# A change to a kernel

A Trainium2 kernel in Tile. Each change is traced through the code before it is run; then its result is given, and at the end why.

## The inputs

From the reference program:

~~~python
D_MODEL = 1024
BATCH = 1
SEQ = 512
DEPTH = 2
GRID_W = 64
CTX_LEN = 256
HEAD_DIM = 64
BRANCH_W = D_MODEL // 2
MIX_W = 2 * BRANCH_W
NA_HEADS = BRANCH_W // HEAD_DIM
NA_WIN_ROWS = 8
NA_WIN_COLS = 16
GQA_HEADS = BRANCH_W // HEAD_DIM
GQA_KV_HEADS = 2
GQA_GROUP = GQA_HEADS // GQA_KV_HEADS
GQA_KV_W = GQA_KV_HEADS * HEAD_DIM
ROPE_THETA = 10000.0
ROPE_FREQS = HEAD_DIM // 4
Q_BLOCK = 128
RWKV_HEADS = BRANCH_W // HEAD_DIM
DECAY_LORA = 32
ICLR_LORA = 32
HY_WIDTH = BRANCH_W
HY_ORDER = 2
HY_POS_BANDS = 16
HY_POS_DIM = 1 + 2 * HY_POS_BANDS
HY_FILTER_HIDDEN = 64
HY_DECAY_TARGET = 1e-2
HY_FAST_DECAY_PCT = 0.3
HY_SLOW_DECAY_PCT = 1.5
NORM_EPS = 1e-6
RWKV_GN_EPS = 64e-5
N_ATTN_LAYERS = (DEPTH + 1) // 2
N_REC_LAYERS = DEPTH // 2
ATTN_SPLITS = (BRANCH_W, BRANCH_W, BRANCH_W, BRANCH_W, BRANCH_W, GQA_KV_W, GQA_KV_W, BRANCH_W)
ATTN_IN = 6 * BRANCH_W + 2 * GQA_KV_W
RWKV_SHIFT_W = 3 * BRANCH_W + 2 * DECAY_LORA + 2 * ICLR_LORA
DEPTH_2 = 1
N_MEM = 256
def setup_inputs(seed=0):
    out = dict(first_inputs(seed))
    for name, value in second_inputs(seed + 1).items():
        if name != "x":
            out[name + "_2"] = value
    return out
def setup_inputs(seed=0):
    import zlib
    import numpy as np
    out = dict(_drawn_inputs(seed))
    spreads = {}
    factors = {'gqa_q_gain': 5.488,
     'gqa_k_gain': 5.287,
     'rwkv_gn_w': 3.266,
     'rwkv_gn_b': 2.762,
     'ffn1_pre_norm_2': 3.41,
     'ffn1_post_norm_2': 4.354,
     'cmp_pos_k_2': 64.0,
     'dn_out_norm_2': 35.923,
     'mem_norm_2': 8.0,
     'mix_post_norm_2': 10.984,
     'ffn2_pre_norm_2': 19.877,
     'ffn2_post_norm_2': 34.564,
     'cmp_pos_v_2': 8.0,
     'cmp_k_w1_2': 7.744,
     'cmp_k_w2_2': 7.523,
     'cmp_v_w1_2': 2.852,
     'rel_bias_2': 6.023}
    for name, (base, spread) in spreads.items():
        noise = np.random.default_rng([zlib.crc32(name.encode()), seed]).standard_normal(out[name].shape)
        drawn = base * np.exp(spread * noise) if base else spread * noise
        out[name] = jnp.asarray(drawn.astype(out[name].dtype))
    for name, factor in factors.items():
        out[name] = (out[name] * factor).astype(out[name].dtype)
    return out
~~~

## The kernel

This version passes the check below. Parts that the changes do not touch are left out, as marked.

~~~python
import itertools
import math
from contextlib import ExitStack, contextmanager
import numpy as np
import concourse.bass as bass
import concourse.tile as tile
from concourse import mybir
F32 = mybir.dt.float32
F32R = mybir.dt.float32r
AF = mybir.ActivationFunctionType
OP = mybir.AluOpType
AX = mybir.AxisListType
PSUM = bass.MemoryType.PSUM
D = 1024
S = 512
CTX = 256
# ... lines 17 to 23 left out
        self.tiles = tiles
# ... lines 25 to 30 left out
        self.tiles = tiles
# ... lines 32 to 38 left out
class Base:
    def __init__(self, tc, es):
        self.tc, self.nc = tc, tc.nc
        nc = self.nc
        P = lambda **kw: es.enter_context(tc.tile_pool(**kw))
        self.const = P(name="const", bufs=1)
        self.small = P(name="small", bufs=4)
        self.ident = self.const.tile([128, 128], F32, name="ident")
        nc.gpsimd.memset(self.ident, 0.0)
        nc.gpsimd.affine_select(self.ident, self.ident, pattern=[[-1, 128]],
                                compare_op=OP.not_equal, fill=1.0, base=0,
                                channel_multiplier=1)
# ... lines 51 to 53 left out
    def weights(self, raw=3, hi=2, lo=2, side="left", size=1024, eng=None):
        P = lambda **kw: self.tc.tile_pool(side=side, **kw)
# ... lines 56 to 64 left out
    def psum(self, cols=512, tag="mm", parts=128):
        pool = getattr(self, tag)
        return pool.tile([parts, cols], F32, name=tag, padded_shape=[128, 512])
# ... lines 68 to 86 left out
    def rstd(self, ss, n, eps, scale=1.0):
# ... lines 88 to 153 left out
class Norm:
# ... lines 155 to 160 left out
    def scale(self, i, x):
# ... lines 162 to 169 left out
def ffn(b, norm, x, w_gate, w_up, w_down, post, done_cb):
    nc, tc = b.nc, b.tc
    FF = 2816
    with ExitStack() as es:
        P = lambda **kw: es.enter_context(tc.tile_pool(**kw))
# ... lines 175 to 239 left out
class Adaln:
# ... lines 241 to 246 left out
        nc.scalar.activation(th, ccols, AF.Tanh, scale=0.5)
# ... lines 248 to 262 left out
        row = pool.tile([128, 512], F32, name="xt", bufs=2)
        nc.vector.tensor_copy(row, p)
        return row
    def modulation(self, pool, place, gcol, A, B, tags, halves=(0, 1)):
        b, nc = self.b, self.b.nc
        for n in [n for h in halves for n in (h, 2 + h)]:
# ... lines 269 to 272 left out
            pv = p.rearrange("p (q j) -> p j q", j=2)
            bv = self.bcol[:, None, 4 * n:4 * n + 4].to_broadcast([128, 2, 4])
            qs = slice(4 * (n % 2), 4 * (n % 2) + 4)
# ... lines 276 to 300 left out
class Softmax:
    def __init__(self, b, work, tags=("mm", "tr"), bufs=3):
        self.b, self.work, self.tags, self.bufs = b, work, tags, bufs
    def probs(self, q, pieces, total, ri=None):
# ... lines 305 to 313 left out
        for j, (k, bias) in enumerate(pieces):
# ... lines 315 to 323 left out
            if bias is None:
# ... lines 325 to 328 left out
                src.append((p, off, m))
            else:
                cut = lambda a: a.rearrange("p (x k) -> p x k", k=bias.shape[2])
                nc.vector.tensor_tensor_reduce(cut(s[:, off:off + m]), cut(p), bias, 1.0, NEG, OP.add, OP.max, mx[:, j:j + 1])
                src.append((s[:, off:off + m], off, m))
# ... lines 334 to 346 left out
    def transpose(self, p, dst, nk):
        b, nc = self.b, self.b.nc
        g = 0
        turn = 0
        while g < nk:
            m = min(3 if nk == 6 else 4, nk - g)
            t = b.psum(m * 128, self.tags[1])
            for j in range(m):
                nc.tensor.transpose(t[:, j * 128:j * 128 + 128], p[:, (g + j) * 128:(g + j) * 128 + 128], b.ident)
            tv = t.rearrange("p (a b) -> p a b", a=m)
            if turn % 2:
                nc.vector.tensor_copy(dst[:, g:g + m], tv)
            else:
                nc.scalar.activation(dst[:, g:g + m], tv, AF.Copy)
            turn += 1
            g += m
# ... lines 363 to 371 left out
def gemm_T(b, w, c0, ncols, hh, hl, segs, evac, first=False, mid=None, pre=None, step=256):
    KT = hh.shape[1]
    todo = []
    for c in range(0, ncols, step):
        n = min(step, ncols - c)
        nj = n // 128
        ps = {}
# ... lines 379 to 388 left out
        def part(kb, wb, s, o, t, ps=ps, nj=nj):
# ... lines 390 to 398 left out
        if mid:
# ... lines 400 to 404 left out
            todo.append((c, nj, ps, half))
            continue
        for kb in range(0, KT // q, 2):
            wb = [block(x, c, n) for x in range(kb, min(kb + 2, KT // q))]
            if first and c == 0:
# ... lines 410 to 421 left out
    for c, nj, ps, half in todo:
# ... lines 423 to 445 left out
        ps = []
# ... lines 447 to 457 left out
def silu2(b, work, dst, p):
# ... lines 459 to 461 left out
    nc.scalar.activation(th, p, AF.Tanh, scale=0.5)
    if dst is None:
        dst = th
    nc.vector.scalar_tensor_tensor(dst, th, 1.0, p, op0=OP.add, op1=OP.mult)
    return dst
def attn_layer(b, I, A, B, gates, modulate, consts, open_x, fill_a, fill_b):
    nc, tc = b.nc, b.tc
    T = S + CTX
# ... lines 470 to 485 left out
    def put(dst, f):
        def evac(j, ps):
            for s, (o, t, _) in enumerate(segs):
                f(dst[:, j, o:o + t], ps[s])
        return evac
    with b.banks(mm=4, tr=2, ac=2), tc.tile_pool(name="attn_h", bufs=1, side="right") as hp, \
# ... lines 492 to 499 left out
        def half(h):
            for k in range(4 * h, 4 * h + 4):
                for s, (o, t, _) in enumerate(segs):
                    x, ts = xT[h][:, k % 4, o:o + t], slice(o, o + t)
                    m, a = A[:, s, k:k + 1], B[:, s, k:k + 1]
                    nc.scalar.activation(hh[:, k, ts], x, AF.Identity, scale=m, bias=a)
                    nc.vector.tensor_scalar(x, x, m, a, op0=OP.mult, op1=OP.add)
                    nc.vector.tensor_sub(hl[:, k, ts], x, hh[:, k, ts].bitcast(F32))
        modulate(work, place, ("tr", "tr"), 0)
        pre = [b.wblock(w_in[0:512, c:c + 256], 4, 256, parts=places[c // 256]) for c in (0, 256)]
        half(0)
        modulate(work, place, ("tr", "tr"), 1)
        def queries(j, ps):
            d = qaT[:, j]
            by = lambda x, how: x.rearrange(f"p ({how}) -> p r b c", b=4, c=16)
            nc.scalar.activation(by(d[:, 0:S], "b c r"), by(ps[0], "r b c"), AF.Copy, scale=0.125)
            nc.scalar.activation(d[:, S:T], ps[1], AF.Copy, scale=0.125)
# ... lines 517 to 531 left out
        for j in range(2):
            for cs in range(2):
                g = gain[:, j + 2 * cs]
                nc.vector.tensor_tensor(rope[:, j, cs], rope[:, j, cs], g[:, None, :].to_broadcast([128, 4, 64]), op=OP.mult)
        gemm_T(b, w_in, 512, 512, hh, hl, segs, put(kaT, lambda d, p: nc.scalar.activation(d, p, AF.Copy)))
        def values(j, ps):
            v = vT[:, j]
            grid = lambda x: x.rearrange("p (r c) -> p r c", c=64)
            by = lambda x: grid(x)[:, :, 8:56].rearrange("p r (g c) -> p g r c", c=8)
            nc.scalar.activation(v[:, 128:512].rearrange("p (g r c) -> p g r c", g=6, r=8), by(ps[0]), AF.Copy)
# ... lines 542 to 544 left out
        def turn_v(j):
            v = vT[:, j]
            for i, n in ((0, 4), (4, 2)):
                p = b.psum(n * 128, "tr")
                for m in range(n):
                    nc.tensor.transpose(p[:, m * 128:m * 128 + 128], v[:, (i + m) * 128:(i + m) * 128 + 128], b.ident)
# ... lines 551 to 557 left out
        def qk(c, i, p):
# ... lines 559 to 571 left out
            nc.vector.tensor_tensor(hv(q), hv(q), r[:, :, None].to_broadcast([128, nh, 64]), op=OP.mult)
# ... lines 573 to 576 left out
            else:
                yo = y[:, 0:2].bitcast(F32)
                ex = lambda a: a[:, :, None, :].to_broadcast([128, nh, 2, 64])
            if i < 4:
                qs = q.rearrange("p (h a s f) -> p h a s f", h=nh, a=2, s=2)
                ts = t.rearrange("p (h a s f) -> p h a s f", h=nh, a=2, s=2)
                sn = rope[:, j, 1, i].rearrange("p (a s f) -> p a s f", a=2, s=2)
                for s in range(2):
                    nc.vector.tensor_tensor(ts[:, :, :, s], qs[:, :, :, 1 - s],
                                            sn[:, None, :, s].to_broadcast([128, nh, 2, 16]), op=OP.mult)
                nc.vector.tensor_tensor(y1, y1, rope[:, j, 0, i][:, None, :].to_broadcast([128, nh, 64]), op=OP.mult)
                nc.vector.tensor_tensor(yo, ex(y1), ex(hv(t)), op=OP.add)
            else:
                nc.vector.tensor_tensor(yo, ex(hv(q)), ex(gain[:, j][:, None, :].to_broadcast([128, nh, 64])), op=OP.mult)
# ... lines 591 to 593 left out
            todo.append((c, i, y))
            if c:
                turn(*todo.pop(0))
        def turn(c, i, y):
            n = 4 if c < 2 else 2
            tp = b.psum(n * 128, "tr")
            for m in range(n):
                nc.tensor.transpose(tp[:, m * 128:m * 128 + 128], y[:, m].bitcast(F32).rearrange("p h d -> p (h d)"), b.ident)
# ... lines 602 to 618 left out
    def open_o():
        op = PL(name="attn_o", bufs=1)
        o_hi.append(op.tile([128, 4, T], F32R, name="oh"))
        o_lo.append(op.tile([128, 4, T], F32R, name="ol"))
    open_o()
    def attend(sm, pr, qT, kT, v, g2, okt):
        for qg in range(3):
            lat = qg < 2
            nk = 6 if lat else 2
            kt0 = 0 if lat else 4
            pT = sm.work.tile([128, 2, nk, 256], F32, name="pT", padded_shape=[128, 2, 6, 256])
            ri = sm.work.tile([128, 2, 2], F32, name="ri2")
            for p in range(2):
                keys = lambda a, e: [k[:, a:e] for k in kT(p)]
                for i in range(2):
                    t = qg * 2 + i
                    q = qT(p)[:, t * 128:t * 128 + 128]
                    pp = sm.probs(q, [(keys(0 if lat else 512, 768), None)], nk * 128, ri[:, i, p:p + 1])
# ... lines 637 to 643 left out
    def gated(sm, o, ri, g2, hi, lo):
        rp = b.psum(256, sm.tags[1])
        rb = sm.work.tile([128, 4, 64], F32, name="ot")
        nc.gpsimd.tensor_scalar(rb, ri.rearrange("q i p -> q (i p)")[:, :, None].to_broadcast([128, 4, 64]), 1.0, 0.0,
                                op0=OP.mult, op1=OP.add)
        for i in range(2):
            nc.tensor.transpose(rp[:, i * 128:i * 128 + 128],
                                rb[:, 2 * i:2 * i + 2].rearrange("q p d -> q (p d)"), b.ident)
# ... lines 652 to 656 left out
    def attend_na(sm, pr, E):
# ... lines 658 to 696 left out
        for qg in range(3):
            lat = qg < 2
            nk = 4 if lat else 2
            pT = sm.work.tile([128, 2, 4, 256], F32, name="pT")
            ri = sm.work.tile([128, 2, 2], F32, name="ri2")
            for x in range(2):
                i = 2 * qg + x
                ps, m = scores(i)
                at = [0, m - 384] if lat else []
                at += [m - 256, m - 128]
                for p in range(2):
                    s = probs(ps[p], m, i, 2 * pr + p, ri[:, x, p:p + 1])
                    t = b.psum(512, "tr")
                    for j, a in enumerate(at):
                        nc.tensor.transpose(t[:, j * 128:j * 128 + 128], s[:, a:a + 128], b.ident)
# ... lines 712 to 714 left out
                    if lat:
                        nc.vector.tensor_copy(pT[:, p, 2:4, xs], tv[:, 2:4])
            o = b.psum(256, "ac")
            for x in range(2):
                i, xs = 2 * qg + x, slice(128 * x, 128 * x + 128)
                tiles = [(4, slice(0, 128)), (5, slice(0, 128))]
                if lat:
# ... lines 722 to 729 left out
            if lat:
# ... lines 731 to 734 left out
    with b.banks(mm=4, tr=2, ac=1, fx=1), tc.tile_pool(name="na_e", bufs=1, side="right") as ep, \
# ... lines 736 to 738 left out
        for pr in range(4):
# ... lines 740 to 744 left out
    with b.banks(mm2=2, tr=2, ac=1, fx=1), ExitStack() as es, tc.tile_pool(name="gq_w", bufs=2, side="right") as work:
        sm = Softmax(b, work, ("mm2", "tr"), 5)
        for pr in range(4):
# ... lines 748 to 756 left out
    def evac(c, i, p):
        cs = slice(c * 256, c * 256 + 256)
        lat = i < 4
        src = I["x"] if lat else I["ctx"]
        r = (i if lat else i - 4) * 128
        xr, t = next(xrs), next(ts)
        nc.gpsimd.dma_start(xr, src[r:r + 128, cs])
        nc.vector.tensor_mul(t, p, gates[:, 0 if lat else 1, cs])
        nc.vector.tensor_add(x1[:, i, cs], t, xr)
        if lat and "x1_dram" in I:
# ... lines 767 to 770 left out
def head_scale(b, work, sq, nt, n, eps, tags=("ac", "tr")):
    nc = b.nc
    p = b.psum(nt * 8, tags[0])
    for pr in range(4):
# ... lines 775 to 788 left out
    for g in range(0, nt, 4):
        m = min(4, nt - g)
        t = b.psum(m * 128, tags[1])
        for i in range(m):
            nc.tensor.transpose(t[0:8, i * 128:i * 128 + 128], ss[:, (g + i) * 8:(g + i) * 8 + 8], b.ident)
        nc.scalar.activation(rows[:, g * 128:(g + m) * 128], t[0:8], AF.Copy)
    return rows
class RecIn:
    def __init__(self, b, I, hold, dram, lath, latl, ctxh, ctxl):
        self.b, self.I, self.vec = b, I, I["rec_cols"]
        self.lath, self.latl = lath, latl
        self.hh, self.hl = Cat([lath, ctxh]), Cat([latl, ctxl])
        T = S + CTX
# ... lines 802 to 820 left out
    def shift(self, work, dst, p, mc, segs):
        nc, vec = self.b.nc, self.vec
        for o, t, _ in segs:
# ... lines 824 to 828 left out
            nc.vector.scalar_tensor_tensor(dst(o, t), s, vec["muh"][:, mc:mc + 1], u, op0=OP.mult, op1=OP.add)
    def recurrent(self, xp, x1, sq, A, B):
        b, nc, tc, vec, r = self.b, self.b.nc, self.b.tc, self.vec, self.r
        T = S + CTX
# ... lines 833 to 835 left out
        with tc.tile_pool(name="rec_h", bufs=1, side="right") as hp, \
                tc.tile_pool(name="rec_w", bufs=2, side="right") as work:
            kT = hp.tile([128, 4, T], F32, name="kT")
# ... lines 839 to 841 left out
            def ev_k(j, ps):
                self.shift(work, lambda o, t: kT[:, j, o:o + t], self.padded(ps, segs), 4 + j, segs)
                nc.sync.dma_start(r["k"][j], kT[:, j])
# ... lines 845 to 847 left out
            gemm_T(b, w, 512, 512, hh, hl, segs, ev_k, first=True)
            def sq_k(pr):
                t = work.tile([128, T], F32, name="vs")
                nc.scalar.activation(t, kT[:, pr], AF.Square, scale=vec["k_k"][:, pr:pr + 1])
# ... lines 852 to 854 left out
            for pr in range(4):
                kk = work.tile([128, T], F32, name="vs")
                for o, t in ((0, 512), (512, 256)):
                    p = b.psum(t, "mm")
                    nc.tensor.matmul(p, b.exp8[:, pr * 128:pr * 128 + 128], rows[:, o:o + t], start=True, stop=True)
                    nc.vector.scalar_tensor_tensor(kk[:, o:o + t], kT[:, pr, o:o + t],
                                                   vec["k_k"][:, pr:pr + 1], p, op0=OP.mult, op1=OP.mult)
                nc.sync.dma_start(r["kk"][pr], kk)
    def values(self):
        b, nc, tc, r = self.b, self.b.nc, self.b.tc, self.r
        T = S + CTX
# ... lines 866 to 880 left out
    def rest(self, at):
        b, nc, tc, vec, r = self.b, self.b.nc, self.b.tc, self.vec, self.r
        w = self.I["rec_w_in"]
        lat = [(0, 512, "mm")]
        with tc.tile_pool(name="rr_w", bufs=2, side="right") as work, b.weights(side="right", size=512):
# ... lines 886 to 892 left out
            def ev_h(j, ps):
                p = self.padded(ps, lat)
# ... lines 895 to 900 left out
            for c0, n, ev in ((2176, 1536, ev_h), (3712, 512, ev_g("ghy")), (1664, 512, ev_g("grw"))):
                for c in range(0, n, 256):
                    with at(turn / 10):
                        gemm_T(b, w, c0 + c, 256, self.lath, self.latl, lat, lambda j, ps: ev(c // 128 + j, ps))
                    turn += 1
CW = math.exp(-0.5) / 2
def rwkv(b, I, r, dram, late, rest, conv):
# ... lines 908 to 914 left out
    with ExitStack() as es:
        P = lambda **kw: es.enter_context(tc.tile_pool(side="left", **kw))
        cp = P(name="rw_c", bufs=1)
        w3 = P(name="rw_3", bufs=4)
        bp = P(name="rw_b", bufs=2)
        scratch = ExitStack()
        wp = scratch.enter_context(tc.tile_pool(name="rw_w", bufs=1, side="left"))
# ... lines 922 to 938 left out
        mask, rsc = I["k_rwmask"], I["k_rwsc"]
# ... lines 940 to 943 left out
        def decays(o, d, h):
            lat, pr0 = o["w"] > 1, 2 * h
            a = wins[d][o["w"]]
            ws, prs = slice(a, a + H), slice(pr0, pr0 + 2)
            n = 3 if lat else 2
# ... lines 949 to 951 left out
            G = wp.tile([128, 2, H], F32, name="G", bufs=2)
            ta = wp.tile([128, 2, H], F32, name="ta")
            kd = wp.tile([128, 2, H], F32, name="kd", bufs=2)
            z = b.mm2.tile([128, 2, 512], F32, name="mm2")
            for j, o_ in enumerate((64 + 32 * d, 32 * d)):
                for q in range(2):
                    nc.tensor.matmul(z[:, j, q * H:q * H + H], wu[o_:o_ + 32, (pr0 + q) * 128:(pr0 + q) * 128 + 128],
                                     r["lora"][o_:o_ + 32, ws], start=True, stop=True, tile_position=(o_, 0))
            for j in range(2):
                for q in range(2):
                    pr = pr0 + q
                    dst = ta[:, q] if j == 0 else G[:, q, ::-1] if d else G[:, q]
                    nc.scalar.activation(dst, z[:, j, q * H:q * H + H], AF.Tanh, scale=0.5,
                                         bias=half[:, 1 - j, d * 4 + pr:d * 4 + pr + 1])
                    if j == 0:
                        nc.gpsimd.tensor_scalar(kd[:, q], ta[:, q], ka[:, 0, pr:pr + 1], ka[:, 1, pr:pr + 1],
                                                op0=OP.mult, op1=OP.add)
            nc.gpsimd.tensor_scalar(G, G, 1.0, 1.0, op0=OP.mult, op1=OP.add)
            Gf = G.rearrange("p a t -> p (a t)")
            nc.vector.tensor_tensor_scan(Gf, rm.rearrange("p a b -> p (a b)"), Gf, 0.0, op0=OP.mult, op1=OP.add)
            EP = wp.tile([128, 4, 65], F32, name="EP")
            nc.gpsimd.memset(EP[:, :, 0:1], 1.0)
            nc.scalar.activation(EP[:, :, 1:65], Gf.rearrange("p (a t) -> p a t", a=4), AF.Exp, scale=-CW)
            nc.scalar.activation(Gf, Gf, AF.Exp, scale=CW)
            nc.gpsimd.tensor_scalar(o["PC"][h][:, d].rearrange("p a c -> p (a c)"), EP[:, :, 64], 1.0, 0.0,
                                    op0=OP.mult, op1=OP.add)
            EPv = EP.rearrange("p (a c) t -> p a c t", a=2)
            nc.gpsimd.tensor_mul(kd, x["k"], kd)
            if lat:
                nc.sync.dma_start(kbd[d, prs, :, ws].rearrange("r p t -> p r t"), kd)
            nc.vector.scalar_tensor_tensor(ta, ta, 1.0, x["kk"], op0=OP.add, op1=OP.mult)
            KR = w3.tile([128, 2, 2, 2, 64], F32, name=f"KR{d}")
            for q, (nm, sh) in enumerate((("kk", 0), ("r", 1)) if lat else (("kk", 0),)):
                (nc.gpsimd if q else nc.vector).tensor_mul(KR[:, :, :, q], chunks(x[nm], d), EPv[:, :, :, sh:sh + 64])
            o["KR"][h].append(KR)
            kT = wp.tile([128, 2, 2, 2, 64], F32, name=f"kT{d}")
# ... lines 988 to 1028 stand in the diff
        def prep(o, h):
            o["PC"].append(w3.tile([128, 2, 2, 2], F32, name="PC"))
# ... lines 1031 to 1039 stand in the diff
                for d in range(2):
                    a = wins[d][o["w"]]
                    nc.sync.dma_start(o["v"][h][d], r["v"][2 * h:2 * h + 2, :, a:a + 128].rearrange("r p t -> p r t"))
        def values(o, h):
            out = []
            for d in range(2):
                v = o["v"][h][d]
                kr = slice(64 * d, 64 * d + 64)
                if d:
                    nc.gpsimd.tensor_scalar(vpad[:, :, 64:192], v[:, :, ::-1], 1.0, 0.0, op0=OP.mult, op1=OP.add)
                VU = bp.tile([128, 2, 256], F32, name=f"VU{d}")
                p = b.psum(512, "iv")
                for c in range(2):
                    for pr in range(2):
                        m = slice(256 * c + 128 * pr, 256 * c + 128 * pr + 128)
                        if d:
                            nc.tensor.transpose(p[:, m], vpad[:, pr, 64 * c:64 * c + 128], b.ident)
                        else:
                            nc.tensor.transpose(p[0:64, m], v[:, pr, 64 * c:64 * c + 64], b.ident)
                nc.scalar.activation(VU[kr].rearrange("p c f -> p (c f)"), p[kr], AF.Copy)
                out.append(VU)
            return out
        def steps(o, c, VU):
            for g in range(2):
                ST[g] = rwkv_step(b, bp, o, VU[g], g, c, ST[g], diag[g], Y, 2 * o["w"] + c)
        def invert(o):
            o["T"] = unit_inverse(b, wp, bp, o["N"], (64, 0), "iv")
        def prep_of(i, h):
            if i < 6:
                if h == 0:
                    ws.append(window(i))
# ... lines 1071 to 1096 left out
        with at(0.8):
            rwkv_bonus(b, I, r, kbd, bonus, "tr")
        rest(at)
        ro = P(name="ro", bufs=2)
        with at(0.95):
            rwkv_out(b, I, r, ro, bonus, Y, slice(1, 3), ("iv", "tr"))
        z = conv(at)
        with at(0.95):
            rwkv_out(b, I, r, ro, bonus, Y, slice(0, 4, 3), ("iv", "tr"))
    return Y, z
def unit_inverse(b, wp, bp, N, u0, tag="tr"):
    nc = b.nc
    L = wp.tile([128, 32, 32], F32, name="inv_n")
    nc.vector.transpose(L, N[:, None, :, 0:32].to_broadcast([128, 2, 16, 32]).rearrange("p e m t -> p t e m"))
    X = wp.tile([128, 32, 16], F32, name="inv_x")
    nc.gpsimd.memset(X, 0.0)
    nc.gpsimd.tensor_scalar(bass.AP(tensor=X.tensor, offset=X.offset, ap=[X.ap[0], [33, 16], [16, 2]]),
                            b.odd[:, None, :].to_broadcast([128, 16, 2]), 1.0, 0.0, op0=OP.mult, op1=OP.add)
    for s in range(31):
        w = s // 2 + 1
        tmp = wp.tile([128, 136], F32, name="inv_t")
        tmp = tmp[:, :(31 - s) * w].rearrange("p (a b) -> p a b", b=w)
        sh = [128, 31 - s, w]
        nc.vector.tensor_tensor(tmp, L[:, s + 1:, s:s + 1].to_broadcast(sh), X[:, s:s + 1, 0:w].to_broadcast(sh),
                                op=OP.mult)
        nc.vector.tensor_add(X[:, s + 1:, 0:w], X[:, s + 1:, 0:w], tmp)
    T = bp.tile([128, 16, 64], F32, name="TT")
    Tn = wp.tile([128, 16, 32], F32, name="inv_n", padded_shape=[128, 32, 32])
    nc.vector.transpose(Tn.rearrange("p m (j e) -> p j e m", e=2), X.rearrange("p t j -> p j t"))
    nc.vector.transpose(T.rearrange("p m (e t) -> p e m t", e=2), Tn[:, None].to_broadcast([128, 2, 16, 32]))
    for u in u0:
        nc.gpsimd.memset(T[u + 32:u + 64, :, 0:32], 0.0)
    mm = nc.tensor.matmul
    P1 = wp.tile([128, 16, 32], F32, name="inv_x")
    for first in (True, False):
        p = b.psum(512, tag)
        for k in range(16):
            ps = slice(k * 32, k * 32 + 32)
            for u in u0:
                r0, r1 = slice(u, u + 32), slice(u + 32, u + 64)
                if first:
                    mm(p[r1, ps], N[r0, k, 32:64], Tn[r0, k], start=True, stop=True, tile_position=(u, u + 32))
                else:
                    mm(p[r0, ps], P1[r1, k], T[r1, k, 32:64], start=True, stop=True, tile_position=(u + 32, u))
# ... lines 1141 to 1151 stand in the diff
    b.nc.tensor.matmul(out[rr, cols], T[rr, k], R[rr, cols], start=True, stop=True, tile_position=(u, u))
def rwkv_step(b, bp, o, VU, h, c, ST, diag, Y, n):
    nc = b.nc
    DG = diag[n % 2]
    heads = [(hd, d) for hd in range(4) for d in range(2)]
    kr = [slice(0, 64), slice(64, 128)]
    ur = kr[::-1]
    R = U = Q = Pb = b.psum(256, "ru")
    Rs = bp.tile([128, 256], F32, name="Rs")
    mm = nc.tensor.matmul
    T, KR, kn = o["T"], o["KR"][h], o["kn"][h]
    hc = lambda hd: slice(hd * 64, hd * 64 + 64)
    for hd, d in heads:
        mm(R[ur[d], hc(hd)], o["AK"][h][kr[d], 4 * c + hd], VU[d][kr[d], c, hc(hd)],
           start=hd == 0, stop=ST is None and hd == 3, skip_group_check=True)
    if ST is not None:
        for pr in range(2):
            for d in range(2):
                mm(R[ur[d], pr * 128:pr * 128 + 128], KR[d][:, pr, c, 0], DG[:, d, pr],
                   start=False, stop=pr == 1, skip_group_check=True)
    nc.vector.tensor_copy(Rs, R)
    for hd, d in heads:
        solve_T(b, U, T, Rs, 64 - 64 * d, 8 * h + 4 * c + hd, hc(hd))
    cp = (lambda o_, i_: nc.vector.tensor_copy(o_, i_)), (lambda o_, i_: nc.scalar.activation(o_, i_, AF.Copy))
# ... lines 1176 to 1178 left out
    if n < 11:
        new = bp.tile([128, 2, 2, 64], F32, name="ST", bufs=3)
        for pr in range(2):
            for d in range(2):
                for q in range(2):
                    mm(Q[64 * q:64 * q + 64, (d * 2 + pr) * 64:(d * 2 + pr) * 64 + 64],
                       kn[d][:, c, pr, 64 * q:64 * q + 64], VU[d][:, c, hc(2 * pr + q)],
# ... lines 1186 to 1192 left out
        nc.vector.tensor_tensor(new, src, o["PC"][h][:, :, :, c:c + 1].to_broadcast([128, 2, 2, 64]), op=OP.mult)
# ... lines 1194 to 1196 left out
    if n > 3:
        for first in (True, False):
            for pr in range(2):
                for d in range(2):
                    for q in range(2):
                        out = Pb[64 * q:64 * q + 64, (d * 2 + pr) * 64:(d * 2 + pr) * 64 + 64]
                        if first:
                            mm(out, DG[:, d, pr, 64 * q:64 * q + 64], KR[d][:, pr, c, 1],
                               start=pr == 0 and d == 0, stop=False, skip_group_check=True)
                        else:
                            mm(out, VU[d][:, c, hc(2 * pr + q)], o["DD"][h][:, d, 4 * c + 2 * pr + q],
# ... lines 1208 to 1222 left out
        for pr in range(4):
# ... lines 1224 to 1236 left out
def rwkv_out(b, I, r, work, bonus, Y, part, tags):
    nc, vec = b.nc, I["rec_cols"]
    n = 2
    N = n * 128
    cut = lambda x: x.rearrange("p (a t) -> p a t", t=128)[:, part]
    for pr in range(4):
        y = cut(Y[:, pr])
        p = b.psum(N, tags[0]).rearrange("p (a t) -> p a t", t=128)
        nc.tensor.matmul(p, b.blk64, y, start=True, stop=True)
        nc.vector.scalar_tensor_tensor(y, p, -1.0 / 64, y, op0=OP.mult, op1=OP.add)
    def sq(pr):
        t = work.tile([128, N], F32, name="t")
# ... lines 1249 to 1251 left out
    for pr in range(4):
# ... lines 1253 to 1256 left out
        p = b.psum(N, tags[pr % 2]).rearrange("p (a t) -> p a t", t=128)
# ... lines 1258 to 1265 left out
def sine(b, work, dst, p, bias, n):
# ... lines 1267 to 1275 left out
    nc.scalar.activation(dst, x, AF.Sin)
# ... lines 1277 to 1286 left out
def hy_spectra(b, I, kn, sd, tag, es):
    nc, tc = b.nc, b.tc
    mm = nc.tensor.matmul
    ep = es.enter_context(tc.tile_pool(name="hs_e", bufs=1, side="left"))
# ... lines 1291 to 1310 left out
    for o in range(2):
        for g in range(2):
            w3 = ep.tile([65, 2, 256], F32, name="w3")
            c0 = o * 512 + g * 256
            nc.sync.dma_start(w3[0:64], I["hy_w3"].rearrange("k (d c) -> k d c", d=2)[:, :, c0:c0 + 256])
            nc.sync.dma_start(w3[64:65], I["hy_b3"].rearrange("k (d c) -> k d c", d=2)[:, :, c0:c0 + 256])
            we = ep.tile([65, 2, 256], F32, name="we")
            nc.vector.tensor_add(we[:, 0], w3[:, 0], w3[:, 1])
            nc.vector.tensor_sub(we[:, 1], w3[:, 0], w3[:, 1])
# ... lines 1320 to 1322 left out
            for m in range(4):
# ... lines 1324 to 1329 left out
                nc.vector.tensor_tensor(t, p.rearrange("p (d c) -> p d c", d=2),
                                        win[:, None, :].to_broadcast([128, 2, 256]), op=OP.mult)
# ... lines 1332 to 1334 left out
                for x in range(2):
                    nc.scalar.activation(s[:, x], t[:, x], AF.Square, scale=I["k_eow"][:, 2 * (m > 0) + x:2 * (m > 0) + x + 1])
# ... lines 1337 to 1343 left out
            nc.vector.tensor_copy(kn[o][g], nrm)
            nc.gpsimd.tensor_tensor(kn[o][g], kn[o][g], b.mhalf[:, :2], op=OP.pow)
            for x in range(2):
                K = ep.tile([128, 2, 2, 256], F32, name="K")
                for f in range(2):
# ... lines 1349 to 1357 left out
                    nc.scalar.activation(t, a, AF.Copy, scale=2.0 / 1024)
# ... lines 1359 to 1361 left out
def hy_conv(b, I, r, kn, sd, zp, tag, at):
    nc, tc = b.nc, b.tc
    vec = I["rec_cols"]
    with ExitStack() as es:
        P = lambda **kw: es.enter_context(tc.tile_pool(side="right", **kw))
# ... lines 1367 to 1378 left out
        def forward(o, g):
            zT = work.tile([128, 4, 256], F32, name="zT", bufs=1)
            for par in range(2):
                p = b.psum(512, tag)
                for i in range(2):
                    for j in range(2):
                        m = slice(256 * i + 128 * j, 256 * i + 128 * j + 128)
                        nc.tensor.transpose(p[:, m], z[2 * g + j][:, 256 * i + par:256 * i + 256:2], b.ident)
                nc.scalar.activation(zT[:, 2 * par:2 * par + 2], p.rearrange("p (i c) -> p i c", i=2), AF.Copy)
            G = work.tile([128, 4, 512], F32, name="G")
# ... lines 1389 to 1417 left out
        def inverse(o, g, G):
            for j in range(2):
                zj = z[2 * g + j]
                p = b.psum(512, tag)
                for par in range(2):
                    for x in range(2):
                        for f in range(2):
                            ms = slice(f * 256 + j * 128, f * 256 + j * 128 + 128)
                            nc.tensor.matmul(p[:, par * 256:par * 256 + 256], G[:, 2 * x + par, ms], inv[2 * x + par][:, f],
# ... lines 1427 to 1430 left out
                nc.scalar.activation(zj, zj, AF.Copy, scale=vec["skip"][:, o, jj:jj + 1])
                zv = zj.rearrange("p (t e) -> p t e", e=2)
                nc.vector.scalar_tensor_tensor(zv, p.rearrange("p (e t) -> p t e", e=2), kn[o][g][:, j:j + 1], zv,
# ... lines 1434 to 1449 left out
def rec_out(b, I, hh, hl, x1, gate, fin, x, norm):
    nc, tc = b.nc, b.tc
    with tc.tile_pool(name="rec_x", bufs=3, side="right") as work:
# ... lines 1453 to 1465 left out
        def done(i):
# ... lines 1467 to 1470 left out
            norm.scale(i, x[:, i])
        w = I["rec_w_out"]
        blk = lambda c, kb, parts=None: b.wblock(w[kb * 512:kb * 512 + 512, c * 256:c * 256 + 256], 4, 256, parts)
# ... lines 1474 to 1479 left out
        for c in range(2):
            parts = [[work.tile([128, 1024], F32R, name=f"ew{kb}{x}", bufs=1) for x in "hl"] if c else None for kb in range(2)]
            wb = [blk(c, kb, parts[kb]) for kb in (1, 0)][::-1]
# ... lines 1483 to 1488 left out
            early.append((pb, wb[0]))
# ... lines 1490 to 1495 left out
def mem_kv(b, I, kmT, vm, tag):
    nc, tc = b.nc, b.tc
    with tc.tile_pool(name="mem_h", bufs=1, side="left") as hp, tc.tile_pool(name="mem_w", bufs=2, side="left") as work:
# ... lines 1499 to 1501 left out
        for i in range(2):
            x = work.tile([128, D], F32, name="xn", bufs=2)
            nc.gpsimd.dma_start(x, I["mem"][i * 128:i * 128 + 128, :])
            xs.append(x)
# ... lines 1506 to 1512 left out
def mix_dn_in(b, I, uh, ul, hold, dnp):
    nc, tc = b.nc, b.tc
    w = I["w_in_2"]
    lat = [(0, 512, "mm")]
    r = {"sm": hold.tile([128, S], F32, name="sm"),
         "dn": [dnp.tile([128, S], F32, name=f"dn{i}") for i in range(12)]}
    with tc.tile_pool(name="mi_w", bufs=2, side="left") as work:
        def small():
# ... lines 1521 to 1527 left out
            nc.scalar.activation(sm, p, AF.Tanh, scale=0.5)
# ... lines 1529 to 1549 left out
            nc.vector.tensor_tensor(y[a4].rearrange("p (c t) -> p c t", c=8), gv[:, :, 63:64].to_broadcast([4, 8, 64]), gv,
# ... lines 1551 to 1555 left out
        def ev_dn(j, ps):
# ... lines 1557 to 1564 left out
            nc.scalar.activation(th, y, AF.Tanh, scale=0.5)
            nc.vector.scalar_tensor_tensor(r["dn"][j], th, 1.0, y, op0=OP.add, op1=OP.mult)
        gemm_T(b, w, 1304, 512, uh, ul, lat, ev_dn, first=True)
        small()
        gemm_T(b, w, 1816, 1024, uh, ul, lat, lambda j, ps: ev_dn(4 + j, ps))
    return r
def mix_gates(b, I, uh, ul, d, work, tag):
    nc = b.nc
    def ev(j, ps):
        t = work.tile([128, S], F32, name="gt")
        nc.scalar.activation(t, ps[0], AF.Tanh, scale=0.5)
        nc.sync.dma_start(d[j], t)
    gemm_T(b, I["w_branch_gate"], 0, 3 * D, uh, ul, [(0, 512, tag)], ev, step=128)
def mix_in(b, I, uh, ul, hold, zp, r, tag):
    nc, tc = b.nc, b.tc
    w = I["w_in_2"]
    lat = [(0, 512, tag)]
# ... lines 1582 to 1587 left out
    with tc.tile_pool(name="mi_w", bufs=2, side="left") as work:
        def ev_z(c, i, p):
            th = work.tile([128, 256], F32, name="zt")
            nc.scalar.activation(th, p, AF.Tanh, scale=0.5)
# ... lines 1592 to 1610 left out
        def ev_q(j, ps):
            x = work.tile([128, 2, S], F32R, name="kl")
            nc.scalar.activation(x[:, 0], ps[0], AF.Copy, scale=-0.125)
# ... lines 1614 to 1617 left out
        gemm_T(b, w, 512, 256, uh, ul, lat, ev_kv, step=128)
        gemm_T(b, w, 768, 128, uh, ul, lat, lambda j, ps: ev_kv(2, ps))
        gemm_T(b, w, 1024, 128, uh, ul, lat, lambda j, ps: ev_kv(3, ps))
        gemm_T(b, w, 0, 512, uh, ul, lat, ev_q, step=128)
# ... lines 1622 to 1631 left out
        gemm_T(b, w, 3360, 512, uh, ul, lat,
               lambda j, ps: nc.scalar.activation(r["qm"][:, j], ps[0], AF.Copy, scale=128.0 ** -0.5), step=128)
def compress(b, I, r, hold):
# ... lines 1635 to 1638 left out
    with tc.tile_pool(name="cmp", bufs=1, side="left") as pool, tc.tile_pool(name="cmp_w", bufs=4, side="left") as wp:
        for kv in range(2):
# ... lines 1641 to 1645 left out
            for g in range(2):
                nc.vector.tensor_tensor(Bp[:, :, g], blocks(src[:, g]), pos[:, :, None].to_broadcast([128, 16, 31]), op=OP.add)
# ... lines 1648 to 1660 left out
            for m in range(2):
                th = pool.tile([128, 62], F32, name="hth")
                nc.scalar.activation(th, ps[m], AF.Tanh, scale=0.5)
# ... lines 1664 to 1680 left out
def rel_strip(b, I, pool, dram):
# ... lines 1682 to 1689 left out
    row = pool.tile([8, 640], F32, name="row")
    for c in range(2):
        p = b.psum(320, "tr", 8)
# ... lines 1693 to 1699 left out
def nsa(b, I, r, kc, vc, E, gn, od, work):
# ... lines 1701 to 1706 left out
    for i in range(4):
# ... lines 1708 to 1710 left out
        for pr in range(4):
# ... lines 1712 to 1714 left out
            for br in range(3):
                for p in range(2):
# ... lines 1717 to 1732 left out
                    nc.scalar.activation(s, s, AF.Exp, scale=-1.0, bias=nm, accum_out=sm)
                    nc.vector.reciprocal(ri, sm)
                    nc.gpsimd.tensor_scalar(s, s, gn[:, i, br * 8 + h:br * 8 + h + 1], ri, op0=OP.mult, op1=OP.mult)
                    t = b.psum(512, "tr")
                    if br == 0:
                        nc.tensor.transpose(t[0:nb, 0:128], s, b.ident)
                        nc.vector.tensor_copy(pC[0:nb, p], t[0:nb, 0:128])
                        continue
                    for j in range(i + 1):
                        nc.tensor.transpose(t[:, j * 128:j * 128 + 128], s[:, j * 128:j * 128 + 128], b.ident)
                    dst, tv = pT[br - 1][:, 0:i + 1, p], t[:, 0:n].rearrange("p (a b) -> p a b", b=128)
                    if br == 1:
                        nc.scalar.activation(dst, tv, AF.Copy)
                    else:
                        nc.vector.tensor_copy(dst, tv)
# ... lines 1748 to 1773 left out
def sm_natural(b, r, hold):
    nc = b.nc
    g = hold.tile([128, 4, 128], F32, name="smn")
    p = b.psum(512, "tr")
    for i in range(4):
        nc.tensor.transpose(p[:, i * 128:i * 128 + 128], r["sm"][:, i * 128:i * 128 + 128], b.ident)
    nc.vector.tensor_copy(g, p.rearrange("p (i c) -> p i c", i=4))
    return g
def deltanet(b, I, r, smn, on, cp, bp, dn_in):
    nc, tc = b.nc, b.tc
    mm = nc.tensor.matmul
    T = {n: cp.tile([128, 4, S], F32, name="T" + n) for n in ("kbe", "qe")}
# ... lines 1786 to 1794 left out
    with tc.tile_pool(name="dn_p", bufs=1, side="left") as pp:
        DS = pp.tile([128, 4, 4, 64], F32, name="DS")
        DI = pp.tile([128, 4, 4, 64], F32, name="DI")
        for hd in range(4):
            p = b.psum(512, "mm")
            mm(p, b.sel4[32:36, hd * 128:hd * 128 + 128], r["sm"][32:36], start=True, stop=True,
               tile_position=(32, 0))
            nc.scalar.activation(gl[:, hd], p[:, 63::64], AF.Exp)
            pv = p.rearrange("p (i h t) -> p i h t", i=4, h=2)
            for h in range(2):
                hr = slice(64 * h, 64 * h + 64)
                nc.vector.tensor_tensor(DI[hr, :, hd], pv[hr, :, h],
                                        smn[hr, :, 32 + hd:33 + hd].to_broadcast([64, 4, 64]), op=OP.subtract)
        nc.vector.tensor_scalar(DI, DI, 0.0, None, op0=OP.min)
        nc.scalar.activation(DI, DI, AF.Exp)
        for i in range(4):
            nc.gpsimd.tensor_mul(DS[:, i], DI[:, i], I["k_dnmask"][:, 0][:, None, :].to_broadcast([128, 4, 64]))
            nc.vector.tensor_mul(DI[:, i], DI[:, i], I["k_dnmask"][:, 1][:, None, :].to_broadcast([128, 4, 64]))
        for i in range(4):
            ts = slice(i * 128, i * 128 + 128)
            x, tl = {}, {}
            for n, o_ in (("q", 0), ("k", 4), ("v", 8)):
                p = b.psum(512, "tr")
                for hd in range(4):
                    nc.tensor.transpose(p[:, hd * 128:hd * 128 + 128], r["dn"][o_ + hd][:, ts], b.ident)
# ... lines 1820 to 1832 left out
                bc = lambda a: a[:, :, None].to_broadcast([128, 4, 128])
# ... lines 1834 to 1849 left out
                for nm, src in outs:
# ... lines 1851 to 1853 left out
                    if nm in T:
                        dst = T[nm][:, :, ts]
                    else:
                        dst = tl[nm] = pp.tile([128, 4, 128], F32, name="t" + nm)
# ... lines 1858 to 1865 left out
            pv = p[:, 0:256].rearrange("p (h t) -> p h t", h=4)
            for u in (0, 32, 64, 96):
                c0, rw = u % 64, slice(u, u + 32)
# ... lines 1869 to 1935 left out
def merge(b, I, br, od, gd, acc, work, tag, out=None):
# ... lines 1937 to 1944 left out
    def ev(j, ps):
        th = work.tile([128, S], F32, name="th", bufs=3)
        nc.gpsimd.dma_start(th, gd[j])
        dst = acc[:, j] if br == 1 else th
        nc.vector.scalar_tensor_tensor(dst, th, 1.0, ps[0], op0=OP.add, op1=OP.mult)
# ... lines 1950 to 1976 left out
def mixer(b, I, norm, hs, dram):
# ... lines 1978 to 1981 left out
    P = lambda es, name, bufs, side: es.enter_context(tc.tile_pool(name=name, bufs=bufs, side=side))
# ... lines 1983 to 1991 left out
    on = bp.tile([128, 4, 512], F32, name="on", bufs=1)
# ... lines 1993 to 2030 left out
def main(tc, I, out):
    nc = tc.nc
    with ExitStack() as es:
        b = Base(tc, es)
        dram = es.enter_context(tc.tile_pool(name="dram", bufs=1, space=bass.MemoryType.DRAM))
        I = dict(I)
# ... lines 2037 to 2046 left out
        first = ExitStack()
        fp = first.enter_context(tc.tile_pool(name="p_first", bufs=1, side="left"))
# ... lines 2049 to 2055 left out
        def open_x():
            yc = hy.enter_context(tc.tile_pool(name="ctx_h", bufs=1, side="right"))
            hp = hx.enter_context(tc.tile_pool(name="lat_h", bufs=1, side="right"))
            lat_hl.extend(hp.tile([128, 8, S], F32R, name=n) for n in ("lath", "latl"))
            hp = hc.enter_context(tc.tile_pool(name="ctx_l", bufs=1, side="right"))
            lat_hl.append(yc.tile([128, 8, CTX], F32R, name="ctxh"))
            lat_hl.append(hp.tile([128, 8, CTX], F32R, name="ctxl"))
# ... lines 2063 to 2068 left out
        kn = [[fp.tile([128, 2], F32, name=f"kn{o}{g}") for g in range(2)] for o in range(2)]
# ... lines 2070 to 2112 left out
        with b.banks(mm2=1, ru=2, tr=1, iv=1, mm=2):
# ... lines 2114 to 2154 left out
        ms = ExitStack()
# ... lines 2156 to 2230 left out
def layout(a):
# ... lines 2232 to 2239 left out
    for q0, k0, n in ((16, 8, 32), (0, 0, 24), (48, 40, 24)):
        t = np.full((8, 16, 15, n), NEG, rpb.dtype)
        for q in range(q0, q0 + 16):
            first = min(max(q - 8, 0), 48)
# ... lines 2244 to 2293 left out
    I = {n: nc.dram_tensor("in_" + n, v.shape, mybir.dt.from_np(v.dtype), kind="ExternalInput").ap()
         for n, v in arrays.items()}
# ... lines 2296 to 2300 left out
~~~

## The check

Each version is built for the chip and then run in the instruction-level simulator with its race detector on. The run must end, and the outputs must be finite and agree with the reference within bounds. A version can fail by a data race, a semaphore race, a deadlock, NaN or inf, wrong values, a read of memory that it has not written, or a refusal by the build. The simulator fills memory that was never written with NaN and refuses most reads of bytes that still belong to an earlier tile. Tile gives a tile its slot at its first write; tiles of one tag take their slots in the order in which the code first writes them, while other ready work may be reordered; a deadlock over slots is found when the kernel is built.

## Change 1, to the kernel above

~~~diff
--- before.py
+++ after.py
@@ -988,41 +988,53 @@
             for q, src in ((1 - d, ta), (d, kd)):
                 nc.vector.tensor_mul(kT[:, :, :, q], chunks(src, d), chunks(G, 0))
             return kT
-        def products(o, d, h, kT):
+        def products(o, h, kT):
             lat = o["w"] > 1
-            kr, u0 = slice(64 * d, 64 * d + 64), 64 - 64 * d
-            n = 128 if lat else 64
-            KR, AK = o["KR"][h][d], o["AK"][h]
+            AK, KR = o["AK"][h], o["KR"][h]
+            ms = slice(8 * h, 8 * h + 8)
             ps = b.mm2.tile([128, 2, 512], F32, name="mm2")
             for c in range(2):
                 for pr in range(2):
-                    for q in range(2):
-                        qs = slice(64 * q, 64 * q + 64)
+                    for x in range(2):
+                        for d in range(2):
+                            for q in range(2):
+                                qs = slice(64 * q, 64 * q + 64)
+                                y = d ^ x
+                                m = 4 * x + 2 * c + pr
+                                nc.tensor.matmul(ps[64 * y:64 * y + 64, q, m * 64:m * 64 + 64], kT[d][qs, pr, c, y],
+                                                 KR[d][qs, pr, c, 0], start=True, stop=True,
+                                                 tile_position=(64 * q, 64 * y))
+            by = lambda v: v.rearrange("p (m q) t -> p q m t", q=2)
+            pv = ps.rearrange("p q (x m t) -> p x q m t", x=2, t=64)
+            for d in range(2):
+                u0 = 64 - 64 * d
+                nc.scalar.activation(by(o["N"][u0:u0 + 32, ms]), pv[u0:u0 + 32, 1], AF.Copy, scale=-0.5)
+                nc.scalar.activation(by(o["N"][u0 + 32:u0 + 64, ms, 0:32]), pv[u0 + 32:u0 + 64, 1, :, :, 32:64],
+                                     AF.Copy, scale=-0.5)
+            nc.vector.tensor_tensor(by(AK), pv[:, 0], mask[:, 0][:, None, None, :].to_broadcast([128, 2, 4, 64]), op=OP.mult)
+            if lat:
+                ps = b.mm2.tile([128, 2, 512], F32, name="mm2")
+                for d in range(2):
+                    for c in range(2):
+                        for pr in range(2):
+                            for q in range(2):
+                                qs = slice(64 * q, 64 * q + 64)
+                                m = 4 * d + 2 * c + pr
+                                nc.tensor.matmul(ps[:, q, m * 64:m * 64 + 64], kT[d][qs, pr, c].rearrange("p x t -> p (x t)"),
+                                                 KR[d][qs, pr, c, 1], start=True, stop=True)
+                pv = ps.rearrange("p q (d m t) -> p d q m t", d=2, t=64)
+                for d in range(2):
+                    nc.vector.tensor_tensor(by(o["DD"][h][:, d]), pv[:, d], mask[:, 1 + d][:, None, None, :].to_broadcast([128, 2, 4, 64]),
+                                            op=OP.mult)
+            for d in range(2):
+                kn = w3.tile([128, 2, 2, 128], F32, name=f"kn{d}")
+                p = b.psum(512, "tr")
+                for c in range(2):
+                    for pr in range(2):
                         m = 2 * c + pr
-                        nc.tensor.matmul(ps[:, q, m * n:m * n + n], kT[qs, pr, c].rearrange("p x t -> p (x t)"),
-                                         KR[qs, pr, c, 0:n // 64].rearrange("p x t -> p (x t)"),
-                                         start=True, stop=True)
-            pv = ps[:, :, 0:4 * n].rearrange("p q (m x t) -> p q m x t", m=4, t=64)
-            by = lambda v: v.rearrange("p (m q) t -> p q m t", q=2)
-            bc = lambda mk, k: mk[:, None, None, :].to_broadcast([k, 2, 4, 64])
-            ms = slice(8 * h, 8 * h + 8)
-            for blk in range(2):
-                rw = slice(u0 + 32 * blk, u0 + 32 * blk + 32)
-                if blk:
-                    nc.scalar.activation(by(o["N"][rw, ms, 0:32]), pv[rw, :, :, 0, 32:64], AF.Copy, scale=-0.5)
-                else:
-                    nc.scalar.activation(by(o["N"][rw, ms]), pv[rw, :, :, 0], AF.Copy, scale=-0.5)
-            nc.vector.tensor_tensor(by(AK[kr]), pv[kr, :, :, 0], bc(mask[kr, 0], 64), op=OP.mult)
-            if lat:
-                nc.vector.tensor_tensor(by(o["DD"][h][:, d]), pv[:, :, :, 1], bc(mask[:, 1 + d], 128), op=OP.mult)
-            kn = w3.tile([128, 2, 2, 128], F32, name=f"kn{d}")
-            p = b.psum(512, "tr")
-            for c in range(2):
-                for pr in range(2):
-                    m = 2 * c + pr
-                    nc.tensor.transpose(p[:, m * 128:m * 128 + 128], kT[:, pr, c].rearrange("p x t -> p (x t)"), b.ident)
-            nc.scalar.activation(kn.rearrange("p c r f -> p (c r f)"), p, AF.Copy, scale=rsc[:, d:d + 1])
-            o["kn"][h].append(kn)
+                        nc.tensor.transpose(p[:, m * 128:m * 128 + 128], kT[d][:, pr, c].rearrange("p x t -> p (x t)"), b.ident)
+                nc.scalar.activation(kn.rearrange("p c r f -> p (c r f)"), p, AF.Copy, scale=rsc[:, d:d + 1])
+                o["kn"][h].append(kn)
         def window(w):
             return {"w": w, "KR": [[], []], "kn": [[], []], "PC": [], "AK": [], "DD": [],
                     "N": bp.tile([128, 16, 64], F32, name="N")}
@@ -1031,9 +1043,7 @@
             o["AK"].append(w3.tile([128, 8, 64], F32, name="AK"))
             if o["w"] > 1:
                 o["DD"].append(w3.tile([128, 2, 8, 64], F32, name="DD"))
-            kT = [decays(o, d, h) for d in range(2)]
-            for d in range(2):
-                products(o, d, h, kT[d])
+            products(o, h, [decays(o, d, h) for d in range(2)])
         def load_values(o):
             o["v"] = [[bp.tile([128, 2, 128], F32, name="vw", bufs=4) for d in range(2)] for h in range(2)]
             for h in range(2):
@@ -1141,11 +1151,7 @@
         pv = p.rearrange("p (m t) -> p m t", m=16)
         for j, u in enumerate(u0):
             rw = slice(u + 32, u + 64) if first else slice(u, u + 32)
-            dst = P1[rw] if first else T[rw, :, 32:64]
-            if j:
-                nc.vector.tensor_copy(dst, pv[rw])
-            else:
-                nc.scalar.activation(dst, pv[rw], AF.Copy)
+            nc.scalar.activation(P1[rw] if first else T[rw, :, 32:64], pv[rw], AF.Copy)
     return T
 def solve_T(b, out, T, R, u, k, cols):
     rr = slice(u, u + 64)
~~~

### Trace

1. The hunks in order.
- Hunk 1a: `products` now takes both directions. A first `mm2` tile holds 64×64 matmuls with an explicit `tile_position=(64 * q, 64 * y)`, column block `m = 4 * x + 2 * c + pr`, bank `q`.
- Hunk 1b: the `N` copies read `pv[..., 1]`, and one 128-partition `tensor_tensor` writes `AK` from `pv[:, 0]`.
- Hunk 1c: for `lat`, a second `mm2` tile holds the `KR[...,1]` products and feeds `DD`.
- Hunk 1d: the `kn` transposes move into a `d` loop (tags `kn0`, `kn1`, `tr`).
- Hunk 2: `prep` calls `products` once, after both `decays`.
- Hunk 3: in `unit_inverse` the `j = 1` evacuation moves from VectorE to ScalarE.

2. What the old code computed. For direction d, the stationary operand was `kT[qs, pr, c]` flattened as `(x t)`, 128 columns. Output partitions 64y..64y+63 therefore held `kT[d][qs, pr, c, y]ᵀ · KR[d][qs, pr, c, x']`. `AK[kr]`, with `kr` starting at 64d, took y = d and x' = 0. `N` rows from `u0 = 64 - 64 * d` took y = 1−d and x' = 0. `DD[:, d]` took all 128 partitions with x' = 1. This agrees with `for q, src in ((1 - d, ta), (d, kd))`: slot d holds `kd`, and slot 1−d holds `ta`.

3. Do the new matmuls put the same products where the readers look? With `y = d ^ x`:
- x=0, d=0: y=0, partitions 0–63, `kT[0][.., 0]`.
- x=0, d=1: y=1, partitions 64–127, `kT[1][.., 1]`.
- x=1, d=0: y=1, partitions 64–127, `kT[0][.., 1]`.
- x=1, d=1: y=0, partitions 0–63, `kT[1][.., 0]`.

For x=0 the partition half is d and the slot is d, which is the old `AK` source. For x=1 the half is 1−d, that is u0 = 64 for d=0 and u0 = 0 for d=1, and the slot is 1−d, which is the old `N` source. The products match.

4. Column indices. First trip c=0, pr=0: m = 0 and 4, columns 0–63 and 256–319. Middle trip c=1, pr=0: m = 2 and 6, columns 128–191 and 384–447. Last trip c=1, pr=1: m = 3 and 7, columns 192–255 and 448–511. The view `"p q (x m t) -> p x q m t", x=2, t=64` gives 512/(2·64) = 4 values of m, at offset 256x + 64m'. That equals `(4 * x + 2 * c + pr) * 64` with m' = 2c+pr, the old m. Each of the 8 column blocks is written on both partition halves (two d) and both banks (two q), so the 32 matmuls cover the whole tile and no read meets unwritten PSUM.

5. Shapes of the evacuations. `pv[u0:u0 + 32, 1]` is [32, q=2, m=4, 64], and `by(o["N"][u0:u0 + 32, ms])` is [32, 2, 4, 64]. `pv[u0 + 32:u0 + 64, 1, :, :, 32:64]` is [32, 2, 4, 32], as is the destination with `0:32`. The starts are 64, 96, 0 and 32, the same rows as the old `rw`. The bytes of `N` written are the same set, so `L` (columns 0:32 of all rows) and `N[r0, k, 32:64]` (rows u..u+31) remain covered.

6. The merged `AK` write. The old form used `mask[kr, 0]` on rows `kr` for each d. The union of the two is `mask[:, 0]` on 128 rows, row for row. The operation has one PSUM input, one SBUF input and three free dims, with all operands starting at partition 0. That is legal for VectorE. `AK` index m·2+q = 4c+2pr+q matches the reader `o["AK"][h][kr[d], 4 * c + hd]`.

7. Are the tile positions legal? The Trainium skill, "TensorE: Matmul & The Clock Gate", states that the row position must equal the start partition of the SBUF operands and the column position that of the PSUM output. Both operands start at `qs` = 64q, and the output `ps[64 * y:64 * y + 64, ...]` starts at 64y. `(64 * q, 64 * y)` is exactly that. Each output is 64 fp32 columns inside one bank.

8. Can two row tiles write one bank? The Trainium skill, "PSUM — Partial Sum Buffer", warns that different row tiles must not write one bank at once, while different column tiles may. `ps[:, q]` is 512 × 4 = 2048 bytes, one bank. Row tile 0 writes only bank 0 and row tile 64 only bank 1, in both new tiles. The two y values share a bank on disjoint partitions as column tiles. The neighbours at the tile change are the `decays` matmuls into `z`, rows 64+32d and 32d, and they are separated from the next writer by the release of the slot after its ScalarE readers. The index `q` in `ps[..., q, ...]` closes this.

9. Written-bits. Every matmul has `start=True, stop=True`. The same page says that a starting matmul clears bits but not data, then overwrites its own outputs. No accumulation group is open, so earlier blocks survive.

10. The `DD` tile. m = 4d+2c+pr runs 0..7 over 128 partitions and both banks, again the full tile. `pv[:, d]` under `"p q (d m t) -> p d q m t"` is offset 256d + 64(2c+pr), and the moving operand `KR[d][qs, pr, c, 1]` is the old x' = 1. That slot is written in `decays` only when `lat`, and the read sits under `if lat`. The x' = 0 slot is written on every window.

11. Slots. `mm2=1` gives one slot. The order per `prep` is now `z`(d=0), `z`(d=1), `ps`, and for `lat` a second `ps`. The readers of the first `ps` are four activations and the `AK` multiply. They need slots for `N` and `AK` at the first write, which the old code also needed inside the first `products` call. The second `ps` needs `DD`, also first written there before. `kT0` and `kT1` are separate tags in `wp`, and both were already live, since the old `prep` built the list before any product. The one new ordering is that `kn0` is first written after both directions' products, and nothing in those products reads `kn`. `tr` tiles are each released by their own activation. The window schedule at lines 1071–1096 is left out. The number of tiles per tag in `w3` and `bp` is unchanged, and no tile grows, so no space sum is needed. No cycle appears in the printed lines.

12. ScalarE and VectorE on the first `ps`. The activations read columns 256–511 of both banks while the `AK` multiply reads columns 0–255 of the same banks and quadrants. Tile serializes same-bank accesses of two engines within one tensor, so these are ordered. There are no hand-written waits in the removed block to lose.

13. Hunk 3. With `u0 = (64, 0)` and `first`, the copies are rows 96–127 and 32–63 into `P1`. In the second pass they are rows 64–95 and 0–31 into `T[rw, :, 32:64]`. The rows, sources and destinations equal the old ones. ScalarE may read PSUM, and `AF.Copy` in fp32 moves the values as the `j = 0` copy does. Both copies read only rows that `mm(p[r1, ps], ...)` or `mm(p[r0, ps], ...)` wrote.

14. Weighing. No step reached a fault. The riskiest new access is the 64×64 tiled matmul group sharing two banks. It is closed by `ps[64 * y:64 * y + 64, q, ...]` with `tile_position=(64 * q, 64 * y)`, which keeps each row tile in its own bank. The remaining risk is a slot cycle in the unprinted schedule. The version is expected to pass.

Verdict before the run: it passes the check (chance of passing: 88 in 100).

### Result

The version passed the check. It also gave the right result on a Trainium2 chip.

## Why change 1 passed

A near version failed with a data race:

~~~text
PsumBankConflict: PSUM bank conflict (core 0): PE WRITE(mm2_7462) and the earlier PE WRITE(mm2_7462) both use PSUM bank 0, partitions 0-31, and nothing orders them: the earlier instruction is PE instruction #3824 and engine PE is only synchronized with PE instructions through #3811. PSUM collision: two Tensor Engine matmuls from different row tiles (stationary operands at SBUF partitions 0 and 64, tiling mode 64x64) write the same PSUM bank quadrant (partitions 0-63 and 0-63) without ordering. The PE array runs different row tiles of one tiling mode concurrently; on trn2 this is NRT error 1004 (PSUM_COLLISION) at 4 or more fp32 columns per matmul and silently wrong sums at 1-2 columns.
[cut]
~~~

From that version to this one:

~~~diff
--- before.py
+++ after.py
@@ -1001,15 +1001,16 @@
                                 qs = slice(64 * q, 64 * q + 64)
                                 y = d ^ x
-                                m = 4 * c + 2 * pr + q
-                                nc.tensor.matmul(ps[64 * y:64 * y + 64, x, m * 64:m * 64 + 64], kT[d][qs, pr, c, y],
+                                m = 4 * x + 2 * c + pr
+                                nc.tensor.matmul(ps[64 * y:64 * y + 64, q, m * 64:m * 64 + 64], kT[d][qs, pr, c, y],
                                                  KR[d][qs, pr, c, 0], start=True, stop=True,
                                                  tile_position=(64 * q, 64 * y))
-            pv = ps[:, 1].rearrange("p (m t) -> p m t", t=64)
+            by = lambda v: v.rearrange("p (m q) t -> p q m t", q=2)
+            pv = ps.rearrange("p q (x m t) -> p x q m t", x=2, t=64)
             for d in range(2):
                 u0 = 64 - 64 * d
-                nc.scalar.activation(o["N"][u0:u0 + 32, ms], pv[u0:u0 + 32], AF.Copy, scale=-0.5)
-                nc.scalar.activation(o["N"][u0 + 32:u0 + 64, ms, 0:32], pv[u0 + 32:u0 + 64, :, 32:64], AF.Copy, scale=-0.5)
-            nc.vector.tensor_tensor(AK, ps[:, 0].rearrange("p (m t) -> p m t", t=64),
-                                    mask[:, 0][:, None, :].to_broadcast([128, 8, 64]), op=OP.mult)
+                nc.scalar.activation(by(o["N"][u0:u0 + 32, ms]), pv[u0:u0 + 32, 1], AF.Copy, scale=-0.5)
+                nc.scalar.activation(by(o["N"][u0 + 32:u0 + 64, ms, 0:32]), pv[u0 + 32:u0 + 64, 1, :, :, 32:64],
+                                     AF.Copy, scale=-0.5)
+            nc.vector.tensor_tensor(by(AK), pv[:, 0], mask[:, 0][:, None, None, :].to_broadcast([128, 2, 4, 64]), op=OP.mult)
             if lat:
                 ps = b.mm2.tile([128, 2, 512], F32, name="mm2")
@@ -1019,10 +1020,11 @@
                             for q in range(2):
                                 qs = slice(64 * q, 64 * q + 64)
-                                m = 4 * c + 2 * pr + q
-                                nc.tensor.matmul(ps[:, d, m * 64:m * 64 + 64], kT[d][qs, pr, c].rearrange("p x t -> p (x t)"),
+                                m = 4 * d + 2 * c + pr
+                                nc.tensor.matmul(ps[:, q, m * 64:m * 64 + 64], kT[d][qs, pr, c].rearrange("p x t -> p (x t)"),
                                                  KR[d][qs, pr, c, 1], start=True, stop=True)
+                pv = ps.rearrange("p q (d m t) -> p d q m t", d=2, t=64)
                 for d in range(2):
-                    nc.vector.tensor_tensor(o["DD"][h][:, d], ps[:, d].rearrange("p (m t) -> p m t", t=64),
-                                            mask[:, 1 + d][:, None, :].to_broadcast([128, 8, 64]), op=OP.mult)
+                    nc.vector.tensor_tensor(by(o["DD"][h][:, d]), pv[:, d], mask[:, 1 + d][:, None, None, :].to_broadcast([128, 2, 4, 64]),
+                                            op=OP.mult)
             for d in range(2):
                 kn = w3.tile([128, 2, 2, 128], F32, name=f"kn{d}")
~~~

The weak point is the group of 32 matmuls of 64×64 in `products`. Its innermost loop alternates `qs` between SBUF partitions 0 and 64, which are two row tiles. The deciding rule is in the Trainium skill, "PSUM — Partial Sum Buffer", and the message states it for one bank quadrant: different row tiles may not write one bank at once. The near version shows that disjoint columns do not help.

`ps[:, q]` is 512 × 4 = 2048 bytes, one bank. `ps[64 * y:64 * y + 64, q, m * 64:m * 64 + 64]` takes the bank from the same `q` as `tile_position=(64 * q, 64 * y)`. Each bank therefore sees one row tile, and `x` moves into the columns through `m = 4 * x + 2 * c + pr`.

The near version had `ps[64 * y:64 * y + 64, x, ...]` with `m = 4 * c + 2 * pr + q`. At c = pr = x = d = 0, both q wrote partitions 0–63 of `ps[:, 0]`, at columns 0–63 and 64–127. Such a pair is likely the one reported: "partitions 0 and 64, tiling mode 64x64", bank 0.

Its `lat` tile, `ps[:, d, ...]`, mixed row tiles in the same way, though no run shows that conflict (not run). This version has `ps[:, q, ...]` there and was also right on the chip.

The trace in hindsight. Step 8 decided it: the bank index `q` equals the row tile.

Step 11 is false in "The one new ordering is that `kn0` is first written after both directions' products". The first writes of `AK` and `DD` also moved, in code order, behind the d=1 copies into `N`; before, they came in the d=0 call. No cycle resulted.

Step 11 also rested on left-out lines: that `mm2=1` is the setting in force around `rwkv`, and the window schedule. The successful build settles the open doubt about a slot cycle there.

To carry over. When tiled matmuls are regrouped inside a multi-bank PSUM tile, check that the index choosing the bank follows the SBUF start partition of the operands, so that no bank quadrant is written by two row tiles without ordering. Disjoint columns do not suffice.
